# A change to a kernel

A Trainium2 kernel in raw Bass. Each change is traced through the code before it is run; then its result is given, and at the end why.

## The inputs

From the reference program:

~~~python
D_MODEL = 1024
BATCH = 1
SEQ = 256
DEPTH = 2
GRID_W = 64
CTX_LEN = 256
N_MIXERS = 3
MOD_CHUNKS = 6
NORM_EPS = 1e-6
SGU_CHUNK = 128
SGU_WIDTH = 2 * D_MODEL
SGU_GROUPS = 8
SGU_GROUP_DIM = SGU_WIDTH // SGU_GROUPS
POOL_WINDOWS = (2, 4, 8, 16)
POOL_WIDTH = D_MODEL
POOL_GROUPS = len(POOL_WINDOWS)
POOL_GROUP_DIM = POOL_WIDTH // POOL_GROUPS
HEAD_DIM = 128
N_Q_HEADS = D_MODEL // HEAD_DIM
N_KV_HEADS = 2
Q_PER_KV = N_Q_HEADS // N_KV_HEADS
AXIS_DIM = HEAD_DIM // 2
ROPE_THETA = 10000.0
ATTN_BLOCK = 128
PEER_HEADS = 8
PEER_KEYS = 128
PEER_EXPERTS = PEER_KEYS * PEER_KEYS
PEER_TOPK = 16
PEER_QDIM = 256
PEER_HALF = PEER_QDIM // 2
PEER_CHUNK = 128
kernel_name = 'hybrid_diffusion_sgu_pool_gqa_peer'
_drawn_inputs = setup_inputs
def setup_inputs(seed: int = 0) -> dict:
    key = jax.random.key(seed)
    ks = iter(jax.random.split(key, 32))
    def nrm(shape, scale):
        return jax.random.normal(next(ks), shape, jnp.float32) * scale
    d = D_MODEL
    n_sgu = len(range(0, DEPTH, N_MIXERS))
    n_pool = len(range(1, DEPTH, N_MIXERS))
    n_attn = len(range(2, DEPTH, N_MIXERS))
    qkv_w = (N_Q_HEADS + 2 * N_KV_HEADS) * HEAD_DIM
    return {
        'x': nrm((BATCH, SEQ, d), 1.0),
        'c': nrm((BATCH, d), 1.0),
        'ctx': nrm((BATCH, CTX_LEN, d), 1.0),
        'c_ctx': nrm((d,), 1.0),
        'ada_w': nrm((DEPTH, d, MOD_CHUNKS * d), 0.5 * d ** -0.5),
        'ada_b': nrm((DEPTH, MOD_CHUNKS * d), 0.02),
        'norm1_g': 1.0 + nrm((DEPTH, d), 0.05),
        'norm2_g': 1.0 + nrm((DEPTH, d), 0.05),
        'sgu_w_in': nrm((n_sgu, d, 2 * SGU_WIDTH), d ** -0.5),
        'sgu_v_gain': 1.0 + nrm((n_sgu, SGU_WIDTH), 0.05),
        'sgu_w_s': nrm((n_sgu, SGU_GROUPS, SGU_CHUNK, SGU_CHUNK), SGU_CHUNK ** -0.5),
        'sgu_b_s': 1.0 + nrm((n_sgu, SGU_GROUPS, SGU_CHUNK), 0.05),
        'sgu_w_out': nrm((n_sgu, SGU_WIDTH, d), SGU_WIDTH ** -0.5),
        'pool_w_in': nrm((n_pool, d, POOL_WIDTH), d ** -0.5),
        'pool_w_grp': nrm((n_pool, POOL_GROUPS, POOL_GROUP_DIM, POOL_GROUP_DIM), POOL_GROUP_DIM ** -0.5),
        'pool_scale': 1.0 + nrm((n_pool, POOL_WIDTH), 0.05),
        'pool_w_out': nrm((n_pool, POOL_WIDTH, d), POOL_WIDTH ** -0.5),
        'attn_w_qkv': nrm((n_attn, d, qkv_w), d ** -0.5),
        'attn_q_gain': 1.0 + nrm((n_attn, HEAD_DIM), 0.05),
        'attn_k_gain': 1.0 + nrm((n_attn, HEAD_DIM), 0.05),
        'attn_w_o': nrm((n_attn, N_Q_HEADS * HEAD_DIM, d), (N_Q_HEADS * HEAD_DIM) ** -0.5),
        'peer_w_q': nrm((DEPTH, d, PEER_HEADS * PEER_QDIM), d ** -0.5),
        'peer_k1': nrm((DEPTH, PEER_HEADS, PEER_KEYS, PEER_HALF), PEER_HALF ** -0.5),
        'peer_k2': nrm((DEPTH, PEER_HEADS, PEER_KEYS, PEER_HALF), PEER_HALF ** -0.5),
        'peer_u': nrm((DEPTH, PEER_EXPERTS, d), d ** -0.5),
        'peer_v': nrm((DEPTH, PEER_EXPERTS, d), PEER_HEADS ** -0.5),
        'final_gain': 1.0 + nrm((d,), 0.05),
    }
def setup_inputs(seed=0):
    import zlib
    import numpy as np
    out = dict(_drawn_inputs(seed))
    spreads = {}
    factors = {'norm2_g': 2.966, 'sgu_v_gain': 4.01, 'sgu_b_s': 4.168, 'pool_scale': 4.04}
    for name, (base, spread) in spreads.items():
        noise = np.random.default_rng([zlib.crc32(name.encode()), seed]).standard_normal(out[name].shape)
        drawn = base * np.exp(spread * noise) if base else spread * noise
        out[name] = __import__('jax').numpy.asarray(drawn.astype(out[name].dtype))
    for name, factor in factors.items():
        out[name] = (out[name] * factor).astype(out[name].dtype)
    return out
~~~

## The kernel

This version passes the check below. Parts that the changes do not touch are left out, as marked.

~~~python
from contextlib import ExitStack
import concourse.bass as bass
import numpy as np
from concourse import mybir
P = 128
D = 1024
KT = D // P
T = 256
TT = T // P
LAYERS = 2
CHUNKS = 6
EPS = 1e-6
# ... lines 13 to 15 left out
HEADS = 8
KEYS = 128
TOPK = 16
HK = HEADS * TOPK
PG = 4
PAD = 8
EXP_TILES = KEYS
RAW = 4
BANKS = 4
HALF = 512
ADA_AT = 32
BAND = KEYS // 2
GRP = 8
NGRP = T // GRP
PAIRS = NGRP // 2
# ... lines 31 to 33 left out
BASE = {}
TOTAL = 0
for _name, _layer, _tiles in STREAM:
    BASE[_name, _layer] = TOTAL
    TOTAL += _tiles
def build(nc, xt_d, c_d, ada_d, adab_d, n1_d, n2_d, fg_d, w_in_d, vg_d, ws_d, bs_d, w_out_d, p_in_d, p_grp_d,
# ... lines 40 to 42 left out
    ds = bass.ds
    stream_dram = {("w_v", 0): w_in_d[SGU_FT:2 * SGU_FT], ("w_u", 0): w_in_d[0:SGU_FT], ("w_out", 0): w_out_d, ("p_in", 1): p_in_d, ("p_out", 1): p_out_d}
    for layer in range(LAYERS):
# ... lines 46 to 48 left out
    ctx = ExitStack()
    with ctx:
        def sb(name, shape, dt=fp32, at=None):
            return (at or ctx).enter_context(nc.sbuf_tensor(name, shape, dt))
        def sem(name):
            return ctx.enter_context(nc.semaphore(name))
        XT = sb("XT", [P, KT, T])
        raw = [sb(f"raw{s}", [P, KT * P]) for s in range(RAW)]
        wH = [sb(f"wH{s}", [P, HALF], f32r) for s in range(4)]
        wL = [sb(f"wL{s}", [P, HALF], f32r) for s in range(4)]
        with ExitStack() as one:
            hH = sb("hH", [P, KT, T], f32r, at=one)
            hL = sb("hL", [P, KT, T], f32r, at=one)
# ... lines 62 to 72 stand in the diff
        n2 = sb("n2", [P, LAYERS * KT])
        fg = sb("fg", [P, KT])
        vg = sb("vg", [P, SGU_FT])
        ps = sb("ps", [P, KT])
        csT = sb("csT", [P, KT])
        gs = sb("gs", [P, 5, KT])
        eps = sb("eps", [P, 1])
# ... lines 80 to 95 stand in the diff
            gH = sb("gH", [P, SGU_FT, T], f32r, at=mix)
            gL = sb("gL", [P, SGU_FT, T], f32r, at=mix)
            vtok = sb("vtok", [P, TT, SGU_W], at=mix)
            sq = sb("sq", [P, KT, T], at=mix)
            hf = sb("hf", [P, KT, T], at=mix)
            bs = sb("bs", [P, SGU_G, P], at=mix)
            ws = sb("ws", [P, SGU_G, P], at=mix)
            keys = sb("keys", [P, 2, HEADS, KEYS], at=mix)
            Z = sb("Z", [P, KT, PAD + T + PAD], at=mix)
        with ExitStack() as ad:
# ... lines 106 to 108 left out
        with ExitStack() as tk:
            sb("under_topk", [P, 80 * T], at=tk)
            S = sb("S", [P, TT, 2 * HEADS, KEYS], at=tk)
            top_v = sb("top_v", [P, TT, 2 * HEADS, TOPK], at=tk)
            top_i = sb("top_i", [P, TT, 2 * HEADS, TOPK], u32, at=tk)
            top_f = sb("top_f", [P, TT, 2 * HEADS, TOPK], at=tk)
            best = sb("best", [P, TT, HEADS, TOPK], at=tk)
            C = sb("C", [P, HEADS, TOPK * TOPK], at=tk)
            M = sb("M", [P, HK // 2, TOPK], at=tk)
            pos = sb("pos", [P, TT, HEADS, TOPK], u32, at=tk)
            pos_ab = sb("pos_ab", [P, 2, TT, HK], u32, at=tk)
            ab = sb("ab", [P, 2, TT, HK], at=tk)
            ex = sb("ex", [P, TT, HEADS, TOPK], at=tk)
            zsum = sb("zsum", [P, TT * HEADS], at=tk)
        with ExitStack() as rr:
            R = sb("R", [P, EXP_TILES, T], at=rr)
        with ExitStack() as oo:
            otok = sb("otok", [P, TT, D], at=oo)
        ring = [ctx.enter_context(nc.psum_tensor(f"ring{b}", [P, 512], fp32)) for b in range(BANKS)]
        O = [ctx.enter_context(nc.psum_tensor(f"O{b}", [P, 512], fp32)) for b in range(4)]
        s_first = sem("s_first")
        s_small = sem("s_small")
        s_const = sem("s_const")
# ... lines 132 to 140 left out
        s_pe = sem("s_pe")
# ... lines 142 to 162 left out
        s_scc = sem("s_scc")
        s_diff = sem("s_diff")
        s_exp = sem("s_exp")
        s_sel = sem("s_sel")
# ... lines 167 to 172 stand in the diff
        s_gH2 = sem("s_gH2")
        s_gL2 = sem("s_gL2")
        s_oc = sem("s_oc")
        s_ot = sem("s_ot")
# ... lines 177 to 182 left out
        def pool_bank(n):
            return O[n % 4]
        def score_bank(b, tt):
            return O[2 * (b % 2) + tt]
        def modcol(layer, chunk, j=0, n=KT):
# ... lines 188 to 194 left out
        NORMS = 2 * LAYERS + 1
        ADA_FRONT, ADA_MLP, ADA_V = 2 * KT, 3 * KT, 7 * KT
        ADA_FROM = EXP_TILES - ADA_V
        W_V, W_U, W_OUT = BASE["w_v", 0], BASE["w_u", 0], BASE["w_out", 0]
# ... lines 199 to 201 left out
        def _(sp):
            def load(src, base, i, s, first=False):
# ... lines 204 to 206 left out
                tile = src[s] if first else src[ds(4 * i + s, 1)]
                sp.dma_start(raw[s][:, :], tile).then_inc(s_raw[s], 16)
            def load_ada(m, s, first=False):
                if not first:
                    sp.wait_ge(s_acc, m - 3)
                sp.dma_start(ada[s][:, :], ada_d[m] if isinstance(m, int) else ada_d[ds(m, 1)]).then_inc(s_ada[s], 16)
            for dst, src in small_loads[:FIRST]:
                sp.dma_start(dst, src).then_inc(s_first, 16)
# ... lines 215 to 221 left out
            for dst, src in small_loads[FIRST:]:
                sp.dma_start(dst, src).then_inc(s_small, 16)
# ... lines 224 to 236 left out
            for name, layer, tiles in STREAM[2:]:
                src, base = stream_dram[name, layer], BASE[name, layer]
# ... lines 239 to 252 left out
        def _(pool):
            pool.memset(ident[:, :], 0.0).then_inc(s_const, 1)
            pool.memset(mean_w[:, :], 1.0 / D).then_inc(s_const, 1)
            pool.memset(eps[:, :], EPS).then_inc(s_const, 1)
# ... lines 257 to 265 stand in the diff
                slot = (2 * s + 1) % 4
                pool.wait_ge(s_h, 8 * i + (2 * (base + s) + 2))
                nc.gpsimd.tensor_tensor(wL[slot][:, :], raw[s % RAW][:, HALF:2 * HALF], wH[slot][:, :].bitcast(fp32),
# ... lines 269 to 275 stand in the diff
            low_second(0, 0, 1)
            for layer in range(LAYERS):
                start, v = (0, BASE["p_in", 1])[layer], BASE["v", layer]
                if layer == 1:
                    pool.wait_ge(s_res, KT)
                    pool.dma_start(keys[:, 0], k1_d[1]).then_inc(s_late, 16)
                    pool.dma_start(keys[:, 1], k2_d[1]).then_inc(s_late, 16)
                    pool.dma_start(UV[:, 0:8, :], p_grp_d).then_inc(s_late, 16)
                with pool.Fori(start // 4, v // 4) as i:
# ... lines 285 to 303 stand in the diff
                    if not (isinstance(q, int) and q < 4):
                        act.wait_ge(s_pe, q - 3)
                    nc.scalar.activation(wH[(2 * s + half) % 4][:, :], raw[s % RAW][:, half * HALF:half * HALF + HALF],
                                         ACT.Copy).then_inc(s_h, 1)
            def ahead(base, i, s):
                split_high(base, i, s + 2)
            def square(j):
                return nc.scalar.activation(sq[:, j, :], XT[:, j, :], ACT.Square).then_inc(s_sq, 1)
            def norm(n):
                act.wait_ge(s_ms, n + 1)
                nc.scalar.activation(std[:, :], O[0][:, 0:T], ACT.Sqrt, bias=eps[:, :]).then_inc(s_std, 1)
                if n == 0:
                    act.wait_ge(s_mod, 1)
                for p in range(4):
                    act.wait_ge(s_xn, 4 * n + p + 1)
                    for k in (2 * p, 2 * p + 1):
                        if n == NORMS - 1:
                            ins = nc.scalar.activation(hf[:, k, :], sq[:, k, :], ACT.Copy, scale=fg[:, k:k + 1])
                        else:
                            ins = nc.scalar.activation(hf[:, k, :], sq[:, k, :], ACT.Identity,
                                                       bias=modcol(n // 2, 3 * (n % 2), k, 1), scale=gs[:, n, k:k + 1])
                    ins.then_inc(s_hf, 1)
# ... lines 326 to 333 left out
                nc.scalar.activation(tick[:, 6:7], eps[:, :], ACT.Gelu)
            act.wait_ge(s_first, 16 * FIRST)
            nc.scalar.activation(csT[:, :], csT[:, :], ACT.Silu).then_inc(s_silu, 1)
            for j in range(KT):
# ... lines 338 to 344 stand in the diff
                if layer == 0:
                    warm()
                    with act.Fori(0, 16 // 4) as i:
                        for s in range(4):
                            ahead(W_V, i, s)
                            nc.scalar.activation(UV[:, ds(4 * i + (SGU_FT + s), 1), :], ring[s][:, 0:T], ACT.Gelu)\
                                .then_inc(s_bank_a, 1)
                    for t in range(16):
                        ahead(W_U, t // 4, t % 4)
                        nc.scalar.activation(UV[:, t, :], ring[t % 4][:, 0:T], ACT.Gelu).then_inc(s_bank_a, 1)
                        if t < 8:
                            c, f = t // 4, t % 4
                            act.wait_ge(s_vt, t + 1)
                            nc.scalar.activation(vtok[:, c, f * 512:f * 512 + 512], O[f][:, :], ACT.Copy)
                            nc.scalar.activation((sq, hf)[c][:, 2 * f:2 * f + 2, :].rearrange("p a b -> p (a b)"), O[f][:, :], ACT.Square,
# ... lines 360 to 369 left out
                    for j in range(KT):
                        for kk in range(2):
                            ahead(W_OUT, j // 2, 2 * (j % 2) + kk)
# ... lines 373 to 377 left out
                else:
                    base = BASE["p_in", 1]
                    for j in range(KT):
                        ahead(base, j // 4, j % 4)
                    for f in range(KT):
                        gated_high(POOL_ORDER[f], SGU_FT + f + 1)
                    base = BASE["p_out", 1]
                    for j in range(KT):
                        ahead(base, j // 4, j % 4)
# ... lines 387 to 392 left out
                with act.Fori(0, 16 // 4) as i:
                    for s in range(4):
                        ahead(BASE["w_q", layer], i, s)
                        nc.scalar.activation(UV[:, ds(4 * i + s, 1), :], ring[s][:, 0:T], ACT.Copy)\
                            .then_inc(s_bank_a, 1)
                def experts(lo, hi):
                    with act.Fori(lo // 4, hi // 4) as i:
                        for s in range(4):
                            ahead(BASE["u", layer], i, s)
                            nc.scalar.activation(R[:, ds(4 * i + s, 1), :], ring[s][:, 0:T], ACT.Gelu)\
# ... lines 403 to 408 left out
                experts(52, 80)
                act.wait_ge(s_sel, layer + 1)
                experts(80, 128)
                act.wait_ge(s_gated, NGRP * (2 * layer + 1))
# ... lines 413 to 437 stand in the diff
                    nc.scalar.activation(otok[:, tt, 0:512], O[2 * tt][:, :], ACT.Copy).then_inc(s_oc, 1)
                for j in range(KT):
                    act.wait_ge(s_res, KT * layer + j + 1)
                    square(j)
                norm(2 * layer + 2)
        @block.vector
        def _(dve):
            steps = [0]
            def step(ins):
                steps[0] += 1
                ins.then_inc(s_vstep, 1)
# ... lines 449 to 451 left out
            def low_first(base, i, s):
                dve.wait_ge(s_h, 8 * i + (2 * (base + s) + 1))
                nc.vector.tensor_tensor(wL[(2 * s) % 4][:, :], raw[s % RAW][:, 0:HALF],
                                        wH[(2 * s) % 4][:, :].bitcast(fp32), ALU.subtract).then_inc(s_l0, 1)
            def ahead(base, i, s):
                low_first(base, i, s + 2)
            def ada_tile(m, s, turn, chunk, k):
                dve.wait_ge(s_ada[s], 16 * turn)
                a, t, w = acc[:, chunk, :], ada[s][:, :], csT[:, k:k + 1]
                if k == 0:
                    nc.vector.tensor_scalar(a, t, w, None, ALU.mult).then_inc(s_acc, 1)
                else:
                    dve.wait_ge(s_acc, m)
                    nc.vector.scalar_tensor_tensor(a, t, w, a, ALU.mult, ALU.add).then_inc(s_acc, 1)
            def modulations(n, chunks, bank, norms):
                lo, hi = chunks[0] * KT, (chunks[-1] + 1) * KT
                dve.wait_ge(s_modp, n)
                last = step(nc.vector.tensor_tensor(mod[:, lo:hi], bank[:, 0:hi - lo], adab[:, lo:hi], ALU.add))
                after(last)
                for m in norms:
                    gain = (n1, n2)[m % 2]
                    last = step(nc.vector.scalar_tensor_tensor(gs[:, m, :], modcol(m // 2, 3 * (m % 2) + 1), 1.0,
                                                               gain[:, m // 2 * KT:m // 2 * KT + KT], ALU.add, ALU.mult))
                after(last)
                nc.vector.memset(tick[:, 0:1], 0.0).then_inc(s_mod, 1)
            def norm(n):
                dve.wait_ge(s_std, n + 1)
                after(step(nc.vector.reciprocal(rstd[:, :], std[:, :])))
                def scaled(p):
                    nc.vector.tensor_tensor(sq[:, 2 * p:2 * p + 2, :], XT[:, 2 * p:2 * p + 2, :],
                                            rstd[:, None, :].to_broadcast([P, 2, T]), ALU.mult).then_inc(s_xn, 1)
                def low(p):
                    dve.wait_ge(s_hH, 4 * n + p + 1)
                    nc.vector.tensor_tensor(hL[:, 2 * p:2 * p + 2, :], hf[:, 2 * p:2 * p + 2, :],
                                            hH[:, 2 * p:2 * p + 2, :].bitcast(fp32), ALU.subtract).then_inc(s_hin, 1)
                scaled(0)
                scaled(1)
                if n in (0, NORMS - 1):
                    scaled(2)
                    scaled(3)
                    if n == 0:
                        modulations(1, (0, 1), ring[0], (0,))
# ... lines 494 to 502 left out
            def residual(layer, chunk, j, bank, half=0):
                return nc.vector.scalar_tensor_tensor(XT[:, j, :], bank[:, half * T:half * T + T],
                                                      modcol(layer, chunk, j, 1), XT[:, j, :], ALU.mult, ALU.add)
# ... lines 506 to 515 left out
            for layer in range(LAYERS):
                if layer == 0:
                    for t in range(16):
                        ahead(W_V, t // 4, t % 4)
                        m = ADA_FRONT + t
                        ada_tile(m, m % 4, m // 4 + 1, t // KT, t % KT)
                    def gate_tile(f):
                        dve.wait_ge(s_mixed, f + 1)
                        g = f // (SGU_FT // SGU_G)
                        nc.vector.scalar_tensor_tensor(
                            hf[:, f % 8, :].rearrange("p (c t) -> p c t", c=TT),
                            O[f % 4][:, 0:T].rearrange("p (c t) -> p c t", c=TT), vg[:, f:f + 1],
                            bs[:, g:g + 1, :].to_broadcast([P, TT, P]), ALU.mult, ALU.add).then_inc(s_sv, 1)
# ... lines 529 to 533 left out
                    def gated_low(f):
                        dve.wait_ge(s_gH, f + 1)
                        nc.vector.tensor_tensor(gL[:, f, :], UV[:, SGU_FT + f, :], gH[:, f, :].bitcast(fp32),
                                                ALU.subtract).then_inc(s_gL, 1)
# ... lines 538 to 569 left out
                    for j in range(KT):
                        for s in range(2):
                            ahead(W_OUT, j // 2, 2 * (j % 2) + s)
                        dve.wait_ge(s_pe, 2 * (W_OUT + 2 * j + 2))
                        residual(0, 2, j, ring[j % 4]).then_inc(s_bank_v, 1)
                else:
                    base = BASE["p_in", 1]
                    W = PAD + T + PAD
# ... lines 578 to 582 left out
                    for j in range(KT):
# ... lines 584 to 589 left out
                        if j % 2 == 0:
                            half = float(1 << g)
# ... lines 592 to 595 left out
                        dve.wait_ge(s_pe, 2 * (base + j + 1))
                        nc.vector.tensor_copy(Z[:, f, PAD:PAD + T], ring[j % 4][:, 0:T]).then_inc(s_bank_v, 1)
# ... lines 598 to 603 left out
                        lo, hi, cur = 1, W - 1, 0
                        for m in range(1, g + 1):
                            r = 1 << (m - 1)
                            lo, hi = lo + r, hi - r
                            after(step(nc.vector.tensor_tensor(lev[1 - cur][:, :, lo:hi], lev[cur][:, :, lo - r:hi - r],
                                                               lev[cur][:, :, lo + r:hi + r], ALU.add)))
                            cur = 1 - cur
                        pooled = vtok[:, 0, 2 * g * T:(2 * g + 2) * T].rearrange("p (c t) -> p c t", c=2)
                        after(step(nc.vector.tensor_tensor(pooled, lev[cur][:, :, PAD:PAD + T],
                                                           UV[:, 8 + g:9 + g, :].to_broadcast([P, 2, T]), ALU.mult)))
                        nc.vector.tensor_tensor(pooled, pooled, z2[:, :, PAD:PAD + T], ALU.subtract).then_inc(s_pooled, 1)
                    def pooled_low(n):
                        f = POOL_ORDER[n]
                        dve.wait_ge(s_gH, SGU_FT + n + 1)
                        nc.vector.tensor_tensor(gL[:, f, :], UV[:, SGU_FT + f, :], gH[:, f, :].bitcast(fp32),
                                                ALU.subtract).then_inc(s_gL, 1)
                    for n, f in enumerate(POOL_ORDER):
                        dve.wait_ge(s_pg, n + 1)
                        nc.vector.tensor_scalar(UV[:, SGU_FT + f, :], pool_bank(n)[:, 0:T], ps[:, f:f + 1], None,
                                                ALU.mult).then_inc(s_gf, 1)
# ... lines 624 to 627 left out
                    base = BASE["p_out", 1]
                    for j in range(KT):
                        ahead(base, j // 4, j % 4)
                        dve.wait_ge(s_pe, 2 * (base + j + 1))
                        residual(1, 2, j, ring[j % 4]).then_inc(s_bank_v, 1)
# ... lines 633 to 640 left out
                def fetch_scores(b):
                    for tt in range(TT):
# ... lines 643 to 650 left out
                for t in range(16):
                    ahead(BASE["w_q", layer], t // 4, t % 4)
# ... lines 653 to 656 left out
                def topk_step(n):
# ... lines 658 to 661 left out
                    elif n < 39:
                        tt, h = (n - 23) // 8, (n - 23) % 8
                        if h == 0:
                            after(steps[0])
                            v = top_v[:, tt, :, :].rearrange("p (h s) k -> p h s k", s=2)
                            after(step(nc.vector.tensor_tensor(
                                C[:, :, :].rearrange("p h (a b) -> p h a b", a=TOPK),
                                v[:, :, 0, :, None].to_broadcast([P, HEADS, TOPK, TOPK]),
                                v[:, :, 1, None, :].to_broadcast([P, HEADS, TOPK, TOPK]), ALU.add)))
                        top16(C[:, h, :], best[:, tt, h, :], pos[:, tt, h, :])
                    elif n == 39:
# ... lines 673 to 677 left out
                        nc.vector.tensor_tensor(ex[:, :, :, :].rearrange("p t h k -> p (t h) k"), b,
                                                b[:, :, 0:1].to_broadcast([P, TT * HEADS, TOPK]),
                                                ALU.subtract).then_inc(s_diff, 1)
                        after(steps[0])
                    elif n == 40:
                        step(nc.vector.tensor_copy(ab[:, :, :, :], pos_ab[:, :, :, :]))
                        step(nc.vector.tensor_copy(top_f[:, :, :, :], top_i[:, :, :, :]))
                        after(steps[0])
                    elif n < 57:
                        tt, side, hh, odd = (n - 41) // 8, (n - 41) // 4 % 2, (n - 41) // 2 % 2, (n - 41) % 2
                        half = HK // 2
# ... lines 689 to 695 stand in the diff
                        else:
                            after(step(nc.vector.tensor_reduce(sel[:, side, tt, hh * half:hh * half + half], M[:, :, :],
                                                               AX.X, ALU.add)))
                    else:
                        dve.wait_ge(s_exp, layer + 1)
                        b = best[:, :, :, :].rearrange("p t h k -> p (t h) k")
                        after(step(nc.vector.tensor_reduce(zsum[:, :], b, AX.X, ALU.add)))
                        after(step(nc.vector.reciprocal(zsum[:, :], zsum[:, :])))
# ... lines 704 to 748 stand in the diff
                    ahead(base, n // 4, n % 4)
                    if n < 58:
# ... lines 751 to 759 stand in the diff
                    gate_step(0, s, 0, first=True)
                with dve.Fori(1, PAIRS - 1) as i:
                    for s in range(4):
                        ahead(base + BAND, i, s)
                        gate_step(i, s, 0)
                for s in range(4):
                    ahead(base + BAND, PAIRS - 1, s)
                    gate_step(PAIRS - 1, s, 0, last=True)
                base = BASE["v", layer]
                dve.wait_ge(s_bank_a, 4 + ACT_EVACS + ACT_PER_LAYER * (layer + 1))
                for s in range(4):
                    ahead(base, 0, s)
                    gate_step(0, s, 1, first=True)
                with dve.Fori(1, PAIRS - 1) as i:
                    for s in range(4):
                        ahead(base, i, s)
                        gate_step(i, s, 1)
                for s in range(4):
                    ahead(base, PAIRS - 1, s)
                    gate_step(PAIRS - 1, s, 1, last=True)
                with dve.Fori(BAND // 4, (ADA_FROM if layer == 0 else 124) // 4) as i:
                    for s in range(4):
                        ahead(base, i, s)
                if layer == 0:
                    for n in range(ADA_FROM, EXP_TILES):
                        ahead(base, n // 4, n % 4)
# ... lines 786 to 788 left out
                    modulations(3, tuple(range(5, 12)), ring[3], (2, 3))
                else:
                    for s in range(2):
                        ahead(base, 31, s)
                dve.wait_ge(s_pe, 2 * (base + EXP_TILES))
                for tt in range(TT):
                    nc.vector.tensor_copy(otok[:, tt, 512:1024], O[2 * tt + 1][:, :]).then_inc(s_oc, 1)
                for j in range(KT):
                    if j % 2 == 0:
                        dve.wait_ge(s_ot, layer * 4 + j // 2 + 1)
                    residual(layer, 5, j, ring[j // 2], j % 2).then_inc(s_res, 1)
                norm(2 * layer + 2)
        @block.tensor
        def _(pe):
            mm = nc.tensor.matmul
            def tile_product(base, i, s, bank, xH, xL, k0=0, first=True, last=True, pairs=None):
                for half in range(2):
                    pe.wait_ge((s_l0, s_l1)[half], 4 * i + (base + s + 1))
                    slot = (2 * s + half) % 4
                    for kk in range(4):
                        k = 4 * half + kk
# ... lines 810 to 812 left out
                        mm(bank[:, 0:T], a, xH[:, k0 + k, :], start=(first and k == 0), stop=False)
                        mm(bank[:, 0:T], a, xL[:, k0 + k, :], start=False, stop=False)
                        ins = mm(bank[:, 0:T], b, xH[:, k0 + k, :], start=False, stop=(last and k == KT - 1))
                    ins.then_inc(s_pe, 1)
            def stage(name, layer, emptied, before, lo=0, hi=None, norm_n=None):
                base = BASE[name, layer]
                tiles = {n: t for n, l, t in STREAM}[name]
                with pe.Fori(lo // 4, (tiles if hi is None else hi) // 4) as i:
                    for s in range(4):
                        pe.wait_ge(emptied, 4 * i + (before + s + 1))
                        tile_product(base, i, s, ring[s], hH, hL,
                                     pairs=(s_hin, 4 * norm_n) if norm_n is not None and s == 0 else None)
            def mean(n, j):
                pe.wait_ge(s_sq, KT * n + j + 1)
                ins = mm(O[0][:, 0:T], mean_w[:, :], sq[:, j, :], start=(j == 0), stop=(j == KT - 1))
                if j == KT - 1:
                    ins.then_inc(s_ms, 1)
            def modulations(chunks, summed, bank):
                pe.wait_ge(s_acc, summed)
                for x in range(chunks):
                    for j in range(KT):
                        ins = mm(bank[:, KT * x + j:KT * x + j + 1], acc[:, x, j * P:j * P + P], ones[:, :],
                                 start=True, stop=True)
                ins.then_inc(s_modp, 1)
            def mix_tile(f):
                if f == 0:
                    pe.wait_ge(s_vn, TT)
                if f >= 4:
                    pe.wait_ge(s_sv, f - 3)
                for c in range(TT):
                    ins = mm(O[f % 4][:, c * P:c * P + P], vtok[:, c, f * P:f * P + P],
                             ws[:, f // (SGU_FT // SGU_G), :], start=True, stop=True)
                ins.then_inc(s_mixed, 1)
            def group_product(n):
# ... lines 847 to 851 left out
                for kk in range(2):
                    at, k = (2 * f + kk) * P, f // 2 * 2 + kk
                    ins = mm(pool_bank(n)[:, 0:T], wg[:, at:at + P], vtok[:, 0, k * T:k * T + T],
                             start=(kk == 0), stop=(kk == 1))
                ins.then_inc(s_pg, 1)
            def scores(layer, j):
                pe.wait_ge(s_bank_a, 4 + ACT_EVACS + ACT_PER_LAYER * layer + j + 1)
                b = j // 4
                if b > 1 and j % 4 == 0:
                    pe.wait_ge(s_scc, 8 * layer + 2 * (b - 1))
                for tt in range(TT):
                    ins = mm(score_bank(b, tt)[:, j % 4 * P:j % 4 * P + P], UV[:, j, tt * P:tt * P + P],
# ... lines 864 to 870 stand in the diff
            pe.wait_ge(s_mod, 1)
            pe.wait_ge(s_small, SMALL)
            for layer in range(LAYERS):
                if layer == 0:
                    stage("w_v", 0, s_bank_a, 0, norm_n=0)
                    for t in range(16):
                        pe.wait_ge(s_bank_a, 16 + t + 1)
                        tile_product(W_U, t // 4, t % 4, ring[t % 4], hH, hL)
                        if t < 8:
# ... lines 880 to 884 left out
                            for q in range(4):
                                ins = nc.tensor.transpose(O[f][:, q * P:q * P + P],
                                                          UV[:, SGU_FT + 4 * f + q, c * P:c * P + P], ident[:, :])
                            ins.then_inc(s_vt, 1)
                        if t == 8:
                            pe.wait_ge(s_vc, 8)
                            modulations(3, ADA_FRONT + ADA_MLP, O[3])
# ... lines 892 to 898 left out
                    for j in range(KT):
# ... lines 900 to 902 left out
                        for kk in range(2):
                            if (j, kk) == (0, 1):
                                pe.wait_ge(s_gL, SGU_FT)
                            tile_product(W_OUT, j // 2, 2 * (j % 2) + kk, ring[j % 4], gH, gL, KT * kk,
                                         first=(kk == 0), last=(kk == 1))
                        if j > 1:
                            mean(1, j - 2)
                else:
                    for j in range(KT):
                        pe.wait_ge(s_bank_v, KT + j + 1)
                        tile_product(BASE["p_in", 1], j // 4, j % 4, ring[j % 4], hH, hL,
# ... lines 914 to 922 left out
                    for j in range(KT):
                        pe.wait_ge(s_bank_v, 2 * KT + j + 1)
                        tile_product(BASE["p_out", 1], j // 4, j % 4, ring[j % 4], gH, gL)
# ... lines 926 to 930 left out
                for t in range(17):
                    if t < 16:
                        pe.wait_ge(s_bank_a, ACT_EVACS + ACT_PER_LAYER * layer + t + 1)
                        tile_product(BASE["w_q", layer], t // 4, t % 4, ring[t % 4], hH, hL,
                                     pairs=(s_hin, 4 * n) if t == 0 else None)
                    if t > 0:
# ... lines 937 to 945 stand in the diff
                pe.wait_ge(s_sel, layer + 1)
                for a in range(3):
                    for tt in range(TT):
                        ins = nc.tensor.transpose(O[a][:, tt * P:tt * P + P], sel[:, a, tt, :], ident[:, :])
                ins.then_inc(s_selT, 1)
                stage("u", layer, s_bank_a, before, 60, BAND)
                def grid_step(i, s, band, first=False, last=False):
                    if s == 0 and not first:
                        grids(i - 1, 1, band)
                    if s == (1 if last else 2):
                        grids(i, 0, band)
                    if s == 2 and last:
                        grids(i, 1, band)
                def banded(i, **place):
                    for s in range(4):
                        pe.wait_ge(s_bank_a, 4 * i + (before + BAND + s + 1))
                        tile_product(BASE["u", layer] + BAND, i, s, ring[s], hH, hL)
# ... lines 963 to 966 left out
                banded(PAIRS - 1, last=True)
                base = BASE["v", layer]
                def values(i, s, first=False, last=False):
                    pe.wait_ge(s_gL2, 4 * i + (layer * EXP_TILES + s + 1))
                    for half in range(2):
                        pe.wait_ge((s_l0, s_l1)[half], 4 * i + (base + s + 1))
                        slot = (2 * s + half) % 4
                        for tt in range(TT):
                            o = O[2 * tt + half]
                            a = gateH[s % 2][:, tt * P:tt * P + P]
                            b = gateL[s % 2][:, tt * P:tt * P + P]
                            mm(o[:, :], a, wH[slot][:, :], start=first, stop=False)
                            mm(o[:, :], a, wL[slot][:, :], start=False, stop=False)
                            ins = mm(o[:, :], b, wH[slot][:, :], start=False, stop=last)
                        ins.then_inc(s_pe, 1)
# ... lines 982 to 990 left out
                for s in range(4):
                    values(PAIRS - 1, s)
                    grid_step(PAIRS - 1, s, 1, last=True)
# ... lines 994 to 996 left out
                for s in range(4):
                    values(31, s, last=(s == 3))
                if layer == 0:
                    pe.wait_ge(s_gated, 2 * NGRP)
                    modulations(7, ADA_FRONT + ADA_MLP + ADA_V, ring[3])
                    pe.wait_ge(s_mod, 3)
                pe.wait_ge(s_oc, 4 * (layer + 1))
                for j in range(KT):
                    for tt in range(TT):
                        ins = nc.tensor.transpose(ring[j // 2][:, (j % 2) * T + tt * P:(j % 2) * T + tt * P + P],
                                                  otok[:, tt, j * P:j * P + P], ident[:, :])
                    if j % 2:
                        ins.then_inc(s_ot, 1)
# ... lines 1010 to 1015 left out
def kernel(**inputs):
# ... lines 1017 to 1021 left out
    arrays = {
        "xt": np.ascontiguousarray(a["x"][0].reshape(T, KT, P).transpose(2, 1, 0)),
        "c": cols(a["c"]),
        "ada": np.ascontiguousarray(a["ada_w"].reshape(LAYERS, KT, P, CHUNKS, D).transpose(0, 3, 1, 2, 4)
                                    .reshape(LAYERS * CHUNKS * KT, P, D)),
# ... lines 1027 to 1054 left out
~~~

## The check

Each version is built for the chip and then run in the instruction-level simulator with its race detector on. The run must end, and the outputs must be finite and agree with the reference within bounds. A version can fail by a data race, a semaphore race, a deadlock, NaN or inf, wrong values, a read of memory that it has not written, or a refusal by the build. The simulator fills memory that was never written with NaN and refuses most reads of bytes that still belong to an earlier tile.

## Change 1, to the kernel above

~~~diff
--- before.py
+++ after.py
@@ -62,11 +62,12 @@
             gateH = [sb(f"gateH{x}", [P, T], f32r, at=one) for x in range(2)]
             gateL = [sb(f"gateL{x}", [P, T], f32r, at=one) for x in range(2)]
         with ExitStack() as one:
-            oneA_v = [sb(f"oneA_v{x}", [P, GRP, BAND], at=one) for x in range(2)]
-            sb("under_oneA_u", [P, 2 * KT * T - 2 * GRP * BAND], at=one)
-            oneA_u = [sb(f"oneA_u{x}", [P, GRP, BAND], at=one) for x in range(2)]
+            oneH_v = [sb(f"oneH_v{x}", [P, GRP, BAND], f32r, at=one) for x in range(2)]
+            oneL_v = [sb(f"oneL_v{x}", [P, GRP, BAND], f32r, at=one) for x in range(2)]
+            sb("under_oneH_u", [P, 2 * KT * T - 4 * GRP * BAND], at=one)
+            oneH_u = [sb(f"oneH_u{x}", [P, GRP, BAND], f32r, at=one) for x in range(2)]
         shared = sb("shared", [P, 2 * KT * T + 4 * T])
-        oneB = [sb(f"oneB{x}", [P, GRP, KEYS]) for x in range(2)]
+        oneB = [sb(f"oneB{x}", [P, GRP, KEYS], f32r) for x in range(2)]
         mod = sb("mod", [P, LAYERS * CHUNKS * KT])
         adab = sb("adab", [P, LAYERS * CHUNKS * KT])
         n1 = sb("n1", [P, LAYERS * KT])
@@ -80,16 +81,20 @@
         mean_w = sb("mean_w", [P, P])
         ident = sb("ident", [P, P])
         iota = sb("iota", [P, KEYS])
-        iota_k = sb("iota_k", [P, TOPK])
-        rstd = sb("rstd", [P, T])
-        std = sb("std", [P, T])
+        with ExitStack() as one:
+            rstd = sb("rstd", [P, T], at=one)
+            std = sb("std", [P, T], at=one)
+            sel = sb("sel", [P, 3, TT, HK], at=one)
+        with ExitStack() as one:
+            oneL_u = [sb(f"oneL_u{x}", [P, GRP, BAND], f32r, at=one) for x in range(2)]
+            gate_rest = sb("gate_rest", [P, T], at=one)
+        shared2 = sb("shared2", [P, 2 * T + 3 * TT * HK])
         tick = sb("tick", [P, 8])
         ssq = sb("ssq", [P, 8])
         ssum = sb("ssum", [P, TT])
         vstd = sb("vstd", [P, TT])
         ones = sb("ones", [P, 1])
-        picks = sb("picks", [P, 3, 2 * GRP])
-        sel = sb("sel", [P, 3, TT, HK])
+        picks = sb("picks", [P, 4, 2 * GRP])
         selT = sb("selT", [P, 3, T])
         with ExitStack() as mix:
             UV = sb("UV", [P, 32, T], at=mix)
@@ -167,6 +172,7 @@
         s_selT = sem("s_selT")
         s_selc = sem("s_selc")
         s_pick = sem("s_pick")
+        s_eq = sem("s_eq")
         s_one = sem("s_one")
         s_grid = sem("s_grid")
         s_gated = sem("s_gated")
@@ -257,9 +263,7 @@
             pool.memset(ones[:, :], 1.0).then_inc(s_const, 1)
             pool.iota(iota[:, :], [[1, KEYS]], base=0, channel_multiplier=0,
                       allow_small_or_imprecise_dtypes=True).then_inc(s_const, 1)
-            pool.iota(iota_k[:, :], [[1, TOPK]], base=0, channel_multiplier=0,
-                      allow_small_or_imprecise_dtypes=True).then_inc(s_const, 1)
-            pool.wait_ge(s_const, 6)
+            pool.wait_ge(s_const, 5)
             pool.affine_select(out=ident[:, :], in_=ident[:, :], compare_op=ALU.not_equal, fill=1.0, base=0,
                                pattern=[[-1, P]], channel_multiplier=1).then_inc(s_const, 1)
             def low_second(base, i, s):
@@ -269,7 +273,7 @@
                                         ALU.subtract).then_inc(s_l1, 1)
             def low_gated(layer, i, s):
                 pool.wait_ge(s_gH2, 4 * i + (layer * EXP_TILES + s + 1))
-                pool.wait_ge(s_const, 7)
+                pool.wait_ge(s_const, 6)
                 nc.gpsimd.tensor_tensor(gateL[s % 2][:, :], R[:, ds(4 * i + s, 1), :].rearrange("p a t -> p (a t)"),
                                         gateH[s % 2][:, :].bitcast(fp32), ALU.subtract).then_inc(s_gL2, 1)
             low_second(0, 0, 0)
@@ -285,19 +289,20 @@
                     for s in range(4):
                         low_second(0, i, s + 2)
                 low_gated(layer, 0, 0)
+                low_gated(layer, 0, 1)
                 with pool.Fori(0, 31) as i:
                     for s in range(4):
-                        low_gated(layer, i, s + 1)
+                        low_gated(layer, i, s + 2)
                         low_second(v, i, s + 2)
                 for s in range(4):
-                    if s < 3:
-                        low_gated(layer, 31, s + 1)
+                    if s < 2:
+                        low_gated(layer, 31, s + 2)
                     if layer < LAYERS - 1 or s < 2:
                         low_second(v, 31, s + 2)
         @block.scalar
         def _(act):
-            def split_high(base, i, s):
-                for half in range(2):
+            def split_high(base, i, s, halves=(0, 1)):
+                for half in halves:
                     q = 8 * i + (2 * (base + s) + half)
                     if half == 0:
                         act.wait_ge(s_raw[s % RAW], 16 * i + (base + s) // 4 * 16 + 16)
@@ -338,7 +343,7 @@
                 square(j)
             split_high(0, 0, 0)
             split_high(0, 0, 1)
-            act.wait_ge(s_const, 7)
+            act.wait_ge(s_const, 6)
             norm(0)
             act.wait_ge(s_small, SMALL)
             for layer in range(LAYERS):
@@ -413,25 +418,30 @@
                 def split_gated(i, s):
                     nc.scalar.activation(gateH[s % 2][:, :], R[:, ds(4 * i + s, 1), :].rearrange("p a t -> p (a t)"),
                                          ACT.Copy).then_inc(s_gH2, 1)
+                def ahead_gated(i, s, band2=False):
+                    base = BASE["v", layer]
+                    split_high(base, i, s + 2, (0,))
+                    if band2:
+                        act.wait_ge(s_gated, NGRP * (2 * layer + 2))
+                    act.wait_ge(s_pe, 8 * i + 2 * (base + s + 1))
+                    act.wait_ge(s_const, 6)
+                    split_gated(i, s + 2)
+                    split_high(base, i, s + 2, (1,))
                 split_gated(0, 0)
+                split_gated(0, 1)
                 last = BAND // 4 - 1
                 with act.Fori(0, last) as i:
                     for s in range(4):
-                        split_gated(i, s + 1)
-                        ahead(BASE["v", layer], i, s)
-                for s in range(4):
-                    if s == 3:
-                        act.wait_ge(s_gated, NGRP * (2 * layer + 2))
-                    split_gated(last, s + 1)
-                    ahead(BASE["v", layer], last, s)
+                        ahead_gated(i, s)
+                for s in range(4):
+                    ahead_gated(last, s, band2=(s == 2))
                 with act.Fori(last + 1, 31) as i:
                     for s in range(4):
-                        split_gated(i, s + 1)
-                        ahead(BASE["v", layer], i, s)
-                for s in range(4):
-                    if s < 3:
-                        split_gated(31, s + 1)
-                    if layer < LAYERS - 1 or s < 2:
+                        ahead_gated(i, s)
+                for s in range(4):
+                    if s < 2:
+                        ahead_gated(31, s)
+                    elif layer < LAYERS - 1:
                         ahead(BASE["v", layer], 31, s)
                 act.wait_ge(s_pe, 2 * (BASE["v", layer] + EXP_TILES))
                 for tt in range(TT):
@@ -689,7 +699,7 @@
                         if not odd:
                             after(step(nc.vector.tensor_tensor(
                                 M[:, :, :], ab[:, side, tt, hh * half:hh * half + half, None].to_broadcast([P, half, TOPK]),
-                                iota_k[:, None, :].to_broadcast([P, half, TOPK]), ALU.is_equal)))
+                                iota[:, None, 0:TOPK].to_broadcast([P, half, TOPK]), ALU.is_equal)))
                             keys_of = top_f[:, tt, :, :].rearrange("p (h s) k -> p h s k", s=2)[:, 4 * hh:4 * hh + 4, side, None, :]
                             m4 = M[:, :, :].rearrange("p (h k) a -> p h k a", h=4)
                             after(step(nc.vector.tensor_tensor(m4, m4, keys_of.to_broadcast([P, 4, TOPK, TOPK]), ALU.mult)))
@@ -704,45 +714,53 @@
                         nc.vector.tensor_tensor(sel[:, 2, :, :].rearrange("p t (h k) -> p (t h) k", h=HEADS), b,
                                                 zsum[:, :, None].to_broadcast([P, TT * HEADS, TOPK]), ALU.mult)\
                             .then_inc(s_sel, 1)
-                def rows_of_key1(x, oneA, lo):
-                    for t in range(GRP * x, GRP * x + GRP):
-                        nc.vector.tensor_scalar(oneA[x][:, t - GRP * x, :], iota[:, lo:lo + BAND], picks[:, 0, t:t + 1],
-                                                picks[:, 2, t:t + 1], ALU.is_equal, ALU.mult)
-                def rows_of_key2(x):
+                def one_hot(x, high, lo):
+                    at = slice(GRP * x, GRP * x + GRP)
+                    nc.vector.tensor_tensor(high[x][:, :, :], iota[:, None, lo:lo + BAND].to_broadcast([P, GRP, BAND]),
+                                            picks[:, 0, at, None].to_broadcast([P, GRP, BAND]), ALU.is_equal)
                     nc.vector.tensor_tensor(oneB[x][:, :, :], iota[:, None, :].to_broadcast([P, GRP, KEYS]),
-                                            picks[:, 1, GRP * x:GRP * x + GRP, None].to_broadcast([P, GRP, KEYS]),
-                                            ALU.is_equal).then_inc(s_one, 1)
+                                            picks[:, 1, at, None].to_broadcast([P, GRP, KEYS]),
+                                            ALU.is_equal).then_inc(s_eq, 1)
+                def times_gates(i, x, band, high, rest):
+                    at = slice(GRP * x, GRP * x + GRP)
+                    dve.wait_ge(s_eq, 2 * i + ((2 * layer + band) * NGRP + x + 1))
+                    rows = high[x][:, :, :].bitcast(fp32)
+                    nc.vector.tensor_tensor(rest[x][:, :, :], rows, picks[:, 3, at, None].to_broadcast([P, GRP, BAND]),
+                                            ALU.mult)
+                    nc.vector.tensor_tensor(high[x][:, :, :], rows, picks[:, 2, at, None].to_broadcast([P, GRP, BAND]),
+                                            ALU.mult).then_inc(s_one, 1)
                 def multiply(i, x, band):
                     dve.wait_ge(s_grid, 2 * i + ((2 * layer + band) * NGRP + x + 1))
                     r = R[:, band * BAND:(band + 1) * BAND, ds(2 * GRP * i + GRP * x, GRP)]
                     nc.vector.tensor_tensor(r, (O, ring)[band][x][:, :].rearrange("p (t n) -> p n t", t=GRP), r,
                                             ALU.mult).then_inc(s_gated, 1)
                 def gate_step(i, s, band, first=False, last=False):
-                    oneA, lo = (oneA_u, oneA_v)[band], band * BAND
+                    high, rest, lo = (oneH_u, oneH_v)[band], (oneL_u, oneL_v)[band], band * BAND
                     if s == 0:
                         if not first or band or layer:
                             dve.wait_ge(s_one, 2 * i + (2 * layer + band) * NGRP)
-                        nc.vector.tensor_copy(picks[:, :, :], selT[:, :, ds(2 * GRP * i, 2 * GRP)]).then_inc(s_pick, 1)
-                        dve.wait_ge(s_pick, i + ((2 * layer + band) * NGRP // 2 + 1))
-                        rows_of_key1(0, oneA, lo)
+                        nc.vector.tensor_copy(picks[:, 0:3, :], selT[:, :, ds(2 * GRP * i, 2 * GRP)]).then_inc(s_pick, 1)
+                        nc.vector.tensor_copy(picks[:, 3, :], gate_rest[:, ds(2 * GRP * i, 2 * GRP)]).then_inc(s_pick, 1)
+                        dve.wait_ge(s_pick, 2 * i + ((2 * layer + band) * NGRP + 2))
+                        one_hot(0, high, lo)
                         if last:
-                            rows_of_key2(0)
+                            times_gates(i, 0, band, high, rest)
                     if s == 1:
                         if not last:
-                            rows_of_key2(0)
+                            times_gates(i, 0, band, high, rest)
                         if not first:
                             multiply(i - 1, 1, band)
                         if last:
-                            rows_of_key1(1, oneA, lo)
-                            rows_of_key2(1)
+                            one_hot(1, high, lo)
+                            times_gates(i, 1, band, high, rest)
                     if s == 2:
                         if last:
                             multiply(i, 0, band)
                             multiply(i, 1, band)
                         else:
-                            rows_of_key1(1, oneA, lo)
+                            one_hot(1, high, lo)
                     if s == 3 and not last:
-                        rows_of_key2(1)
+                        times_gates(i, 1, band, high, rest)
                         multiply(i, 0, band)
                 base = BASE["u", layer]
                 for n in range(BAND):
@@ -751,9 +769,13 @@
                         topk_step(n)
                     if n == 62:
                         dve.wait_ge(s_selT, layer + 1)
-                        for a in range(3):
+                        for a in range(2):
                             nc.vector.tensor_copy(selT[:, a, :], O[a][:, 0:T]).then_inc(s_selc, 1)
-                        dve.wait_ge(s_selc, 3 * (layer + 1))
+                        high = selT[:, 2, :]
+                        nc.vector.tensor_copy(high.bitcast(f32r), O[2][:, 0:T]).then_inc(s_selc, 1)
+                        dve.wait_ge(s_selc, 4 * layer + 3)
+                        nc.vector.tensor_tensor(gate_rest[:, :], O[2][:, 0:T], high, ALU.subtract).then_inc(s_selc, 1)
+                        dve.wait_ge(s_selc, 4 * (layer + 1))
                 dve.wait_ge(s_bank_a, 4 + ACT_EVACS + ACT_PER_LAYER * layer + 16 + BAND)
                 for s in range(4):
                     ahead(base + BAND, 0, s)
@@ -864,7 +886,7 @@
                              keys[:, j % 2, j // 2, :], start=True, stop=True)
                     if j % 4 == 3:
                         ins.then_inc(s_sc, 1)
-            pe.wait_ge(s_const, 7)
+            pe.wait_ge(s_const, 6)
             for j in range(KT):
                 mean(0, j)
             modulations(2, ADA_FRONT, ring[0])
@@ -937,9 +959,11 @@
                         scores(layer, t - 1)
                 def grids(i, x, band):
                     pe.wait_ge(s_one, 2 * i + ((2 * layer + band) * NGRP + x + 1))
-                    dst, oneA = (O, ring)[band][x], (oneA_u, oneA_v)[band][x]
+                    dst, high, rest = (O, ring)[band][x], (oneH_u, oneH_v)[band][x], (oneL_u, oneL_v)[band][x]
                     for t in range(GRP):
-                        ins = mm(dst[:, t * BAND:(t + 1) * BAND], oneB[x][:, t, :], oneA[:, t, :], start=True, stop=True)
+                        grid = dst[:, t * BAND:(t + 1) * BAND]
+                        mm(grid, oneB[x][:, t, :], high[:, t, :], start=True, stop=False)
+                        ins = mm(grid, oneB[x][:, t, :], rest[:, t, :], start=False, stop=True)
                     ins.then_inc(s_grid, 1)
                 before = ACT_EVACS + ACT_PER_LAYER * layer + 16
                 stage("u", layer, s_bank_a, before, 0, 60)
~~~

### Trace

1. The diff, in order.
 - Overlay A, over `shared`: `oneA_v/u` become `oneH_v`, `oneL_v`, `oneH_u` (f32r); `oneB` becomes f32r.
 - Overlay B, new: `rstd`, `std`, `sel` lie under `oneL_u`, `gate_rest`, sized by `shared2`. `iota_k` goes; `picks` gets 4 rows.
 - New semaphore `s_eq`. The `s_const` targets drop from 7 and 6 to 6 and 5.
 - Pool: `low_gated` runs two tiles ahead instead of one.
 - ACT: `split_high(halves)`, `ahead_gated`, two opening `split_gated`.
 - DVE: the top-k mask uses `iota[:, None, 0:TOPK]`; `one_hot` and `times_gates` replace the row functions; `s_pick` gets 2 per pair and `s_selc` 4 per layer.
 - PE: `grids` does two matmuls per token.

2. Sizes of the overlays in floats per partition. A, first view: 2048 + 2048 + 4·256 = 5120. Second view: `oneH_v` 0–1024, `oneL_v` 1024–2048, filler 4096 − 2048 = 2048, `oneH_u` 4096–5120. `shared` is 4096 + 1024 = 5120. B, first view: `rstd` 0–256, `std` 256–512, `sel` 512–1280. Second view: `oneL_u0` 0–512, `oneL_u1` 512–1024, `gate_rest` 1024–1280. `shared2` is 512 + 768 = 1280. Outside the overlays, `iota_k` gives back 16 and `picks` takes 16. Net growth is nil.

3. Does anything in overlay B get written while its other name is live? `gate_rest` lies on `sel[:, 2]`. It is written at n = 62 after `dve.wait_ge(s_selT, layer + 1)`, and that increment rides the last transpose reading `sel`. `oneL_u` is written later still on DVE. `rstd` and `std` were last used in `norm(2*layer+1)`, before the w_q stage. In the other direction, ACT rewrites `std` after `s_ms`, which needs squares after `s_res`, which come after all grids and gating. Layer 1's `sel` writes follow DVE's own `s_grid` waits for every layer-0 grid. `gate_rest` must survive band 1, and nothing printed rewrites those bytes before layer 1's top-k. Each direction is ordered.

4. Overlay A: `oneL_v` newly covers the back half of `hH`. Its first write is in band 1, after `dve.wait_ge(s_bank_a, 4 + ACT_EVACS + ACT_PER_LAYER * (layer + 1))`, which counts the evacuation of the last u tile, so PE has finished with `hH`. `oneH_u` against `gateH`/`gateL`: ACT's two opening writes follow `s_gated >= NGRP * (2 * layer + 1)`, and each such multiply waited for its grid. Closed for both buffers.

5. Constants: ident, mean_w, eps, ones, iota make 5, then affine_select makes 6. All printed waits fit. `iota[:, None, 0:TOPK]` holds 0 to 15, the values of the former `iota_k`.

6. Gate split at n = 62, layer 0: two copies give `s_selc` 1 and 2, the rounded copy 3, wait 3, subtract gives 4, wait 4. Layer 1 waits 7 and 8. The subtract has one PSUM input, `O[2]`, and one SBUF input, which is legal. `high` goes through an f32r output and is read back as fp32; the remainder is written to `gate_rest`. PE next writes `O[2]` only in `values`, far behind `s_one`.

7. `picks`: pair i raises `s_pick` twice; 16 pairs give 32 = NGRP per band. Pair 0 waits 2, pair 15 waits 32, band 1's first 34. All four rows are written before reading. Refill waits `s_one` 2i + base, and the reads precede that increment on the same queue. The Trainium skill says the vector engine's queue is strict FIFO, so the un-incremented `rest` write is behind the later `s_one` too.

8. `one_hot` and `times_gates`: can the in-place multiply read a stale `high`? The Trainium skill warns that a same-engine read after write needs a semaphore. `s_eq` rides the following `oneB` write, and `times_gates` waits 2i + base + x + 1 (pair 0: 1 and 2; pair 15: 31 and 32). Within `times_gates`, `rest` reads `high`, then `high` is overwritten element by element from itself at the same addresses. `one_hot(0)` overwrites slot 0 only after `multiply(i-1, 0)` saw its grid; `one_hot(1)` at s == 2 comes after `multiply(i-1, 1)` at s == 1. In the last pair, s == 1 also performs that multiply first. The reuse is protected.

9. `grids`: for each t, start=True clears the bank's bits and writes 64 columns, then start=False adds onto just those columns, whose bits are set. The next t clears bits but not data, and t's sum is already complete. Both operands are f32r, N is 64, t = 7 ends at column 512, within the bank. Arithmetic: one-hots are exact, `high` gate values are already rounded, and the remainder carries the lost bits, so accuracy stays near fp32.

10. Does `ahead_gated` protect `gateH` and keep running? Let m = 4i + s. It splits half 0 of tile m+2, waits `s_pe` 2(base+m+1), meaning values(m) finished, writes `gateH[m % 2]`, then half 1, whose own wait q−3 is the same number. values(m) had waited `s_gL2`, so Pool's read of that slot is finished as well, and Pool's write of `gateL[m % 2]` follows `s_gH2`. values(m+2) needs only work hanging on values(m). Pool takes gated(m+2) then second half(m+2), the order in which ACT releases them.

11. Counts: ACT splits 2 + 60 + 4 + 60 + 2 = 128 tiles; Pool 2 + 124 + 2 = 128. The last indices are 31·4 + 3 = 127. Layer 0's s = 2, 3 at i = 31 still fetch weight tiles 128 and 129; layer 1 drops them, as before.

12. Suspicion: a cycle at the band change. At i = 15, s = 2 ACT wants R row 64 and waits `s_gated` 64 (layer 0). DVE at s = 2 first does `low_first` of tile 64, needing only half 0, which ACT issued before the wait. Then `multiply(15, 0)` and `multiply(15, 1)` need grids PE issues after values(61) and values(62). values(62) needs gated(62), issued at m = 60, and both weight halves of 62, also from m = 60. `grids(15, 1)` needs `times_gates(15, 1)`, done at DVE s = 1, whose `low_first(63)` needs ACT's m = 61. Nothing depends on ACT's half 1 of tile 64. No cycle.

13. A middle pair, i = 5: DVE s = 1 does `low_first(23)`, needing values(21) half 0, then `times_gates(5, 0)`, then waits for `grids(4, 1)`, issued after values(20). PE's values(22), then `grids(5, 0)`, needs that `s_one`, which waits on nothing later. At s = 3 DVE's `low_first(25)` needs values(23), which PE reaches after `grids(5, 0)`. It advances.

14. Weighed: the unseen lines 403–408 and 982–990 are not shown as changed. The riskiest new accesses are `gate_rest` over `sel`, closed by `s_selT`, and the band-change wait, closed by half 0 preceding it. No fault was found, so the forecast is that the version passes.

Verdict before the run: it passes the check (chance of passing: 87 in 100).

### Result

The version passed the check.

## Why change 1 passed

A near version was refused by the build:

~~~text
AssertionError: ran out of SBUF while allocating tensor R (dt.float32[128, 128, 256]); need 131072B, have 130720B (base=98624, top=229344)
  line 1077, in kernel: build(nc, *args, out)
  line 129, in build: R = sb("R", [P, EXP_TILES, T], at=rr)
  line 52, in sb: return (at or ctx).enter_context(nc.sbuf_tensor(name, shape, dt))
~~~

From that version to this one (the hunks that bear on the fault; 5 others are left out):

~~~diff
--- before.py
+++ after.py
@@ -82,5 +82,4 @@
         ident = sb("ident", [P, P])
         iota = sb("iota", [P, KEYS])
-        iota_k = sb("iota_k", [P, TOPK])
         with ExitStack() as one:
             rstd = sb("rstd", [P, T], at=one)
@@ -89,4 +88,5 @@
         with ExitStack() as one:
             oneL_u = [sb(f"oneL_u{x}", [P, GRP, BAND], f32r, at=one) for x in range(2)]
+            gate_rest = sb("gate_rest", [P, T], at=one)
         shared2 = sb("shared2", [P, 2 * T + 3 * TT * HK])
         tick = sb("tick", [P, 8])
@@ -96,5 +96,5 @@
         ones = sb("ones", [P, 1])
         picks = sb("picks", [P, 4, 2 * GRP])
-        selT = sb("selT", [P, 4, T])
+        selT = sb("selT", [P, 3, T])
         with ExitStack() as mix:
             UV = sb("UV", [P, 32, T], at=mix)
@@ -702,5 +700,5 @@
                             after(step(nc.vector.tensor_tensor(
                                 M[:, :, :], ab[:, side, tt, hh * half:hh * half + half, None].to_broadcast([P, half, TOPK]),
-                                iota_k[:, None, :].to_broadcast([P, half, TOPK]), ALU.is_equal)))
+                                iota[:, None, 0:TOPK].to_broadcast([P, half, TOPK]), ALU.is_equal)))
                             keys_of = top_f[:, tt, :, :].rearrange("p (h s) k -> p h s k", s=2)[:, 4 * hh:4 * hh + 4, side, None, :]
                             m4 = M[:, :, :].rearrange("p (h k) a -> p h k a", h=4)
@@ -742,6 +740,7 @@
                         if not first or band or layer:
                             dve.wait_ge(s_one, 2 * i + (2 * layer + band) * NGRP)
-                        nc.vector.tensor_copy(picks[:, :, :], selT[:, :, ds(2 * GRP * i, 2 * GRP)]).then_inc(s_pick, 1)
-                        dve.wait_ge(s_pick, i + ((2 * layer + band) * NGRP // 2 + 1))
+                        nc.vector.tensor_copy(picks[:, 0:3, :], selT[:, :, ds(2 * GRP * i, 2 * GRP)]).then_inc(s_pick, 1)
+                        nc.vector.tensor_copy(picks[:, 3, :], gate_rest[:, ds(2 * GRP * i, 2 * GRP)]).then_inc(s_pick, 1)
+                        dve.wait_ge(s_pick, 2 * i + ((2 * layer + band) * NGRP + 2))
                         one_hot(0, high, lo)
                         if last:
@@ -776,5 +775,5 @@
                         nc.vector.tensor_copy(high.bitcast(f32r), O[2][:, 0:T]).then_inc(s_selc, 1)
                         dve.wait_ge(s_selc, 4 * layer + 3)
-                        nc.vector.tensor_tensor(selT[:, 3, :], O[2][:, 0:T], high, ALU.subtract).then_inc(s_selc, 1)
+                        nc.vector.tensor_tensor(gate_rest[:, :], O[2][:, 0:T], high, ALU.subtract).then_inc(s_selc, 1)
                         dve.wait_ge(s_selc, 4 * (layer + 1))
                 dve.wait_ge(s_bank_a, 4 + ACT_EVACS + ACT_PER_LAYER * layer + 16 + BAND)
~~~

The tightest place is SBUF space. `R` needs 131072 bytes per partition, and the message's allocator gave the near version 130720, a shortage of 352. That budget comes from the message.

The near version kept `iota_k` (16 floats, 64 bytes) and held the gate remainder in `selT = sb("selT", [P, 4, T])`, a fourth row of 256 floats, 1024 bytes. The passing version drops both, 1088 bytes in all, which by arithmetic leaves 1088 − 352 = 736 bytes spare.

The line that keeps it right is `gate_rest = sb("gate_rest", [P, T], at=one)`. Its overlay already holds `oneL_u` in floats 0 to 1024 of `shared2`'s 1280, so the remainder takes 1024 to 1280 and costs nothing. Those bytes are `sel[:, 2]`. `dve.wait_ge(s_selT, layer + 1)` precedes the remainder's write, and its increment rides the last transpose reading `sel`.

The mask needs values 0 to 15, which `iota[:, None, 0:TOPK]` supplies. Row 3 of `picks` is copied from `gate_rest` separately, so `s_pick` rises by 2 per pair and the wait counts `2 * i + ((2 * layer + band) * NGRP + 2)`.

The trace in hindsight. The forecast was right. Step 2 decided the risk that the near version shows: `shared2` stays at 1280 floats, and `picks` grows by the 16 that `iota_k` gives back. It did not total SBUF; the message supplies that. Step 3 closes the reuse of `sel[:, 2]`.

Steps 3, 4, 12 and 13 lean partly on left-out lines: the earlier norm calls, the lines before `split_gated`, and the middle `values` and `grid_step` loop. The pass settles for the simulator the doubts about the fit, the overlay order, a cycle at the band change and the accuracy of the two-matmul grids. It does not settle a run on the chip, which is not run.

To carry over. When a change adds a buffer beside a large last allocation such as `R`, add the bytes of every grown and removed tensor, and for a buffer laid over another, find the wait that ends the last read of the old name.
